# A change to a kernel

A Trainium2 kernel in Tile. Each change is traced through the code before it is run; then its result is given, and at the end why.

## The inputs

From the reference program:

~~~python
D_MODEL = 1024
BATCH = 1
SEQ = 512
DEPTH = 2
GRID_W = 64
CTX_LEN = 256
H_RET = 4
DK_RET = 64
DV_RET = 128
H_ATT = 8
KV_ATT = 2
HD_ATT = 64
H_M = 4
DK_M = 64
DV_M = 128
CHUNK = 128
Q_BLOCK = 128
D_FF = 2816
CONV_W = 3
ROPE_THETA = 10000.0
NORM_EPS = 1e-6
SPLIT_SIZES = (H_RET * DK_RET, H_RET * DK_RET, H_RET * DV_RET, H_RET * DV_RET,
               H_ATT * HD_ATT, KV_ATT * HD_ATT, KV_ATT * HD_ATT,
               H_M * DK_M, H_M * DK_M, H_M * DV_M, H_M * DV_M, 2 * H_M, 2 * H_M,
               3 * D_MODEL)
N_IN = sum(SPLIT_SIZES)
kernel_name = "hybrid_ret_gqa_mlstm_convffn_dit"
_drawn_inputs = setup_inputs
def setup_inputs(seed: int = 0) -> dict:
    key = jax.random.key(seed)
    ks = jax.random.split(key, 32)
    f32 = jnp.float32
    beta = (8.0 * DEPTH) ** -0.25
    nrm = lambda k, shape, sc: jax.random.normal(k, shape, f32) * sc
    f_off = sum(SPLIT_SIZES[:12])
    b_in = nrm(ks[7], (DEPTH, N_IN), 0.02).at[:, f_off:f_off + 2 * H_M].add(
        jnp.tile(jnp.linspace(3.0, 6.0, H_M, dtype=f32), 2))
    gamma = 1.0 - 2.0 ** (-5.0 - jnp.arange(H_RET, dtype=f32))
    ret_decay_logit = jnp.log(gamma / (1.0 - gamma))[None, None, :] + nrm(ks[8], (DEPTH, 2, H_RET), 0.1)
    return {
        "x": nrm(ks[0], (BATCH, SEQ, D_MODEL), 1.0),
        "c": nrm(ks[1], (BATCH, D_MODEL), 1.0),
        "ctx": nrm(ks[2], (BATCH, CTX_LEN, D_MODEL), 1.0),
        "c_ctx": nrm(ks[3], (D_MODEL,), 1.0),
        "w_mod": nrm(ks[4], (DEPTH, D_MODEL, 6 * D_MODEL), D_MODEL ** -0.5),
        "b_mod": nrm(ks[5], (DEPTH, 6 * D_MODEL), 0.01),
        "w_in": nrm(ks[6], (DEPTH, D_MODEL, N_IN), D_MODEL ** -0.5),
        "b_in": b_in,
        "ret_decay_logit": ret_decay_logit,
        "ret_gn_g": 1.0 + nrm(ks[9], (DEPTH, H_RET * DV_RET), 0.02),
        "attn_qn_g": 1.0 + nrm(ks[10], (DEPTH, HD_ATT), 0.02),
        "attn_kn_g": 1.0 + nrm(ks[11], (DEPTH, HD_ATT), 0.02),
        "mlstm_gn_g": 1.0 + nrm(ks[12], (DEPTH, H_M * DV_M), 0.02),
        "w_br_ret": nrm(ks[13], (DEPTH, H_RET * DV_RET, D_MODEL), (H_RET * DV_RET) ** -0.5 * beta),
        "w_br_att": nrm(ks[14], (DEPTH, H_ATT * HD_ATT, D_MODEL), (H_ATT * HD_ATT) ** -0.5 * beta),
        "w_br_mlstm": nrm(ks[15], (DEPTH, H_M * DV_M, D_MODEL), (H_M * DV_M) ** -0.5 * beta),
        "w_out": nrm(ks[16], (DEPTH, D_MODEL, D_MODEL), D_MODEL ** -0.5 * beta),
        "ln1_g": 1.0 + nrm(ks[17], (DEPTH, D_MODEL), 0.02),
        "ln1_b": nrm(ks[18], (DEPTH, D_MODEL), 0.02),
        "w_up": nrm(ks[19], (DEPTH, D_MODEL, 2 * D_FF), D_MODEL ** -0.5),
        "conv_w": nrm(ks[20], (DEPTH, CONV_W, 2 * D_FF), CONV_W ** -0.5),
        "conv_b": nrm(ks[21], (DEPTH, 2 * D_FF), 0.02),
        "w_down": nrm(ks[22], (DEPTH, D_FF, D_MODEL), D_FF ** -0.5 * beta),
        "ln2_g": 1.0 + nrm(ks[23], (DEPTH, D_MODEL), 0.02),
        "ln2_b": nrm(ks[24], (DEPTH, D_MODEL), 0.02),
    }
def setup_inputs(seed=0):
    import zlib
    import numpy as np
    out = dict(_drawn_inputs(seed))
    spreads = {}
    factors = {'ctx': 3.386,
     'b_mod': 6.553,
     'ret_gn_g': 35.625,
     'attn_qn_g': 25.604,
     'attn_kn_g': 26.205,
     'mlstm_gn_g': 51.679,
     'conv_b': 7.489}
    for name, (base, spread) in spreads.items():
        noise = np.random.default_rng([zlib.crc32(name.encode()), seed]).standard_normal(out[name].shape)
        drawn = base * np.exp(spread * noise) if base else spread * noise
        out[name] = __import__('jax').numpy.asarray(drawn.astype(out[name].dtype))
    for name, factor in factors.items():
        out[name] = (out[name] * factor).astype(out[name].dtype)
    return out
~~~

## The kernel

This version passes the check below. Parts that the changes do not touch are left out, as marked.

~~~python
import contextlib
import functools
import numpy as np
import concourse.bass as bass
import concourse.tile as tile
from concourse import mybir
F32 = mybir.dt.float32
F32R = mybir.dt.float32r
BF = mybir.dt.bfloat16
AF = mybir.ActivationFunctionType
OP = mybir.AluOpType
PSUM = bass.MemoryType.PSUM
DRAM = bass.MemoryType.DRAM
TCKW = dict(schedule_with_timeline_sim=True)
D = 1024
DEPTH = 2
SEQ = 512
CTX = 256
GRID_W = 64
D_FF = 2816
# ... lines 21 to 28 stand in the diff
O_LI, O_LF, O_G = 3840, 3848, 3856
FM_COLS = ([O_QM, O_QM + 128, O_KM, O_KM + 128] + [O_PM + 128 * i for i in range(4)]
# ... lines 31 to 37 stand in the diff
C_RF = C_MB + 128
C_COS = C_RF + 1024
C_SIN = C_COS + 256
C_POS = C_SIN + 256
C_ND = C_POS + 2
C_SM = C_ND + 4
C_END = C_SM + 8
def _constants():
    c = np.zeros((128, C_END), np.float32)
    p = np.arange(128, dtype=np.float32)
    c[:, C_ID:C_ID + 128] = np.eye(128)
    dif = p[None, :] - p[:, None]
    c[:, C_DF:C_DF + 128] = np.maximum(dif, 0)
    c[:, C_DB:C_DB + 128] = np.maximum(-dif, 0)
# ... lines 52 to 64 left out
    c[:, C_MF:C_MF + 128] = np.where(dif >= 0, 0, -1e30)
    c[:, C_MB:C_MB + 128] = np.where(dif <= 0, 0, -1e30)
# ... lines 67 to 69 left out
    tok = np.arange(SEQ)
    row = (tok // GRID_W).astype(np.float32)
    col = (tok % GRID_W).astype(np.float32)
    fr = (np.float32(10000.0) ** (-np.arange(16, dtype=np.float32) / np.float32(16))).astype(np.float32)
    cs = np.zeros((SEQ, 2, 2, 16), np.float32)
    sn = np.zeros((SEQ, 2, 2, 16), np.float32)
    for half, a in ((0, row), (1, col)):
        ang = (a[:, None] * fr[None, :]).astype(np.float32)
        cs[:, half, 0] = cs[:, half, 1] = np.cos(ang)
        sn[:, half, 0] = -np.sin(ang)
        sn[:, half, 1] = np.sin(ang)
    c[:, C_COS:C_COS + 256] = cs.reshape(4, 128, 64).transpose(1, 0, 2).reshape(128, 256)
    c[:, C_SIN:C_SIN + 256] = sn.reshape(4, 128, 64).transpose(1, 0, 2).reshape(128, 256)
    return c
def layout(inputs):
    f = {k: np.asarray(v) for k, v in inputs.items()}
    A = {}
    A["x"] = f["x"].reshape(SEQ, D)
    A["ctx"] = f["ctx"].reshape(CTX, D)
    A["cT"] = np.stack([f["c"].reshape(8, 128).T, f["c_ctx"].reshape(8, 128).T], axis=2)
    w = f["w_mod"].reshape(DEPTH, 2, 4, 128, 24, 256)
    A["wmod"] = w.transpose(0, 4, 1, 3, 2, 5).reshape(DEPTH, 24, 2, 128, 1024)
    A["bmodT"] = f["b_mod"].reshape(DEPTH, 6, 8, 128).transpose(0, 3, 1, 2).reshape(DEPTH, 128, 48)
    w_in, b_in = f["w_in"], f["b_in"]
    glb = np.zeros((DEPTH, 128), np.float32)
    for dst, src in ((0, O_LI), (32, O_LI + 4), (64, O_LF), (96, O_LF + 4)):
        glb[:, dst:dst + 4] = b_in[:, src:src + 4]
# ... lines 97 to 114 stand in the diff
    A["gnT"] = np.concatenate([f["mlstm_gn_g"].reshape(DEPTH, 4, 128).transpose(0, 2, 1),
                               f["ret_gn_g"].reshape(DEPTH, 4, 128).transpose(0, 2, 1)], 2)
    A["qkg"] = np.concatenate([f["attn_qn_g"], f["attn_kn_g"]], 1)
    dl = f["ret_decay_logit"]
    t = np.zeros((DEPTH, 128, 16), np.float32)
# ... lines 120 to 126 left out
    A["dlog"] = t
    for n in ("ln1_g", "ln1_b", "ln2_g", "ln2_b"):
        A[n] = f[n]
    A["cst"] = _constants()
    return {k: np.ascontiguousarray(v) for k, v in A.items()}
def bc(ap, dim, n):
    shape = list(ap.shape)
    shape.insert(dim, n)
    return ap.unsqueeze(dim).to_broadcast(shape)
class Mixer:
    def __init__(self):
        self.t = 0.0
        self.bg = []
        self.done = set()
    def cost(self, us):
        self.t += us
    def add(self, gen, need=()):
        self.bg.append([gen, set(need), 0.0])
    def step_bg(self, force):
        best = None
        for e in self.bg:
            if e[1] <= self.done:
# ... lines 149 to 179 left out
def _program(es, nc, tc, I, OUT):
    V, S, G, SP = nc.vector, nc.scalar, nc.gpsimd, nc.sync
    M = Mixer()
    def mm(out, lhsT, rhs, **kw):
        n = 1
        for d in out.shape[1:]:
            n *= d
        r = {F32: 1.7, BF: 0.43}.get(rhs.dtype, 0.425 if n >= 256 else 1.7)
        M.cost(n * r / 1e3)
        nc.tensor.matmul(out, lhsT, rhs, **kw)
# ... lines 190 to 192 left out
    cst = es.enter_context(tc.tile_pool(name="cst", bufs=1))
    wp = es.enter_context(tc.tile_pool(name="wp", bufs=2))
    xp = es.enter_context(tc.tile_pool(name="xp", bufs=1))
    sp = es.enter_context(tc.tile_pool(name="sp", bufs=1))
    psg = es.enter_context(tc.tile_pool(name="psg", bufs=3, space=PSUM))
    psp = es.enter_context(tc.tile_pool(name="psp", bufs=5, space=PSUM))
    dr = es.enter_context(tc.tile_pool(name="dr", bufs=1, space=DRAM))
    def St(name="s", dt=F32):
        return sp.tile([128, 774], dt, name=name, tag="S", bufs=16)
    def Ht(name="h", dt=F32):
        return sp.tile([128, 512], dt, name=name, tag="H", bufs=12)
    def Xt(name="xres"):
        return sp.tile([128, 6192], F32, name=name, tag="X", bufs=1)
    def stg(name="stg"):
        return wp.tile([128, 768], F32, name=name, tag="stg", bufs=3)
    def small(n, name="sm"):
        return sp.tile([128, 24], F32, name=name, tag="small", bufs=17)[:, :n]
    def pt(name="p"):
        return psp.tile([128, 512], F32, name=name, tag="p")
    def gt(name="g"):
        return psg.tile([128, 512], F32, name=name, tag="g")
    def ctile(shape, name, dt=F32, bufs=1):
        return cst.tile(shape, dt, name=name, tag=name, bufs=bufs)
    cT = ctile([128, 8, 2], "cT")
    with tc.high_priority():
        SP.dma_start(out=cT, in_=I["cT"])
    selm = ctile([128, 8], "selm")
    SP.dma_start(out=selm, in_=I["cst"][:, C_SM:C_SM + 8])
    bmodT = [ctile([128, 48], f"bmod{l}") for l in range(DEPTH)]
    modc = [ctile([128, 6, 8, 2], f"modc{l}") for l in range(DEPTH)]
    ident = ctile([128, 128], "ident")
    selh = ctile([128, 4, 128], "selh")
    rf = ctile([128, 2, 512], "rf")
    nd = ctile([128, 4], "nd")
    pos = ctile([128, 2], "pos")
    identb = ctile([128, 128], "identb", BF)
# ... lines 229 to 235 stand in the diff
    SP.dma_start(out=ident, in_=I["cst"][:, C_ID:C_ID + 128])
    def late_consts():
        SP.dma_start(out=bmodT[1], in_=I["bmodT"][1])
        SP.dma_start(out=selh, in_=I["cst"][:, C_SEL:C_SEL + 512])
        SP.dma_start(out=rf, in_=I["cst"][:, C_RF:C_RF + 1024])
        SP.dma_start(out=nd, in_=I["cst"][:, C_ND:C_ND + 4])
        SP.dma_start(out=pos, in_=I["cst"][:, C_POS:C_POS + 2])
        V.tensor_copy(identb, ident)
        m = Ht("maskf")
        SP.dma_start(out=m[:, :256], in_=I["cst"][:, C_MF:C_MF + 256])
        V.tensor_copy(maskb, m[:, :256])
    sc_ = ctile([128, 8, 38], "silc")
# ... lines 248 to 252 left out
    V.scalar_tensor_tensor(sc_[:, :, 6:8], ct_t.rearrange("p (a b) -> p a b", b=2), 1.0,
                           cth.rearrange("p (a b) -> p a b", b=2), op0=OP.add, op1=OP.mult)
    dr_x = dr.tile([6, 128, D], F32, name="dr_x")
    dr_g = dr.tile([24, 128, 768], F32, name="dr_g")
# ... lines 257 to 263 stand in the diff
        with tc.high_priority():
            M.wdma = SP.dma_start(out=raw[:, :n], in_=src)
        return raw
    def wblock(src, n=1024):
        raw = wload(src, n)
        h = wp.tile([128, 1024], F32R, name="wh", tag="wh", bufs=2)
        l = wp.tile([128, 1024], F32R, name="wl", tag="wl", bufs=2)
# ... lines 271 to 275 left out
    def flush_mod():
        if not mod_tail:
            return
        part = mod_tail[0][1]
        pm = pt("pm")
        for i in range(2):
            mm(pm[:, 8 * i:8 * i + 8], part[:, 128 * i:128 * i + 128], selm, start=True, stop=True)
        p4 = pm[:, :16].rearrange("p (k u s) -> p k u s", k=2, s=2)
        for u, ((l, idx, q), _) in enumerate(mod_tail):
            V.scalar_tensor_tensor(modc[l][:, idx, 2 * q:2 * q + 2], p4[:, :, u], 1.0 if idx in (1, 4) else 0.0,
                                   bc(bmodT[l][:, 8 * idx + 2 * q:8 * idx + 2 * q + 2], 2, 2), op0=OP.add, op1=OP.add)
        mod_tail.clear()
    def mod_unit(l, idx, q):
        u = len(mod_tail) % 4
        pp = pt("pp")
        for half in range(2):
            raw = wload(I["wmod"][l, idx * 4 + q, half]).rearrange("p (k n) -> p k n", k=4)
            for k in range(4):
                mm(pp[32 * k:32 * k + 32, :256], sc_[:, 4 * half + k, 6 - 2 * u:38 - 2 * u], raw[:, k, :],
                   start=(half == 0), stop=(half == 1))
        M.cost(-2.4)
# ... lines 297 to 303 stand in the diff
            V.tensor_tensor(part, pp[:, :256], part, op=OP.add)
        mod_tail.append(((l, idx, q), part))
    modq = [(0, i, q) for i in (2, 3, 4, 5) for q in range(4)] + [(1, i, q) for i in range(6) for q in range(4)]
    def tmod(l, idx, n=1):
        for _ in range(n):
            if modq and modq[0][:2] <= (l, idx):
                mod_unit(*modq.pop(0))
    def need_mod(l, idx):
        while modq and modq[0][:2] <= (l, idx):
            mod_unit(*modq.pop(0))
        if any(e[0][:2] <= (l, idx) for e in mod_tail):
            flush_mod()
    def gate_rows(rows, l, idx, nstream, key):
        need_mod(l, idx)
        pend = []
        for s in range(nstream):
            r = []
            rows.append(r)
            for hf in range(2):
                dg = Ht("dg")
                with tc.issue_after(M.xl.ins):
                    V.tensor_tensor(dg.rearrange("p (k f) -> p k f", k=4), bc(ident, 1, 4),
                                    bc(modc[l][:, idx, 4 * hf:4 * hf + 4, s], 2, 128), op=OP.mult)
                pend.append((r, dg))
        yield 4
        for r, dg in pend:
            p = pt("pgr")
            mm(p, ones, dg, start=True, stop=True)
# ... lines 332 to 335 left out
        M.done.add(key)
    def bc_rows(src):
        r = []
        for hf in range(2):
            t = Ht("lnrow")
            SP.dma_start(out=t, in_=src[512 * hf:512 * hf + 512].unsqueeze(0).to_broadcast([128, 512]))
# ... lines 342 to 345 left out
        V.tensor_scalar(t, var, scale, EPS, op0=OP.mult, op1=OP.add)
# ... lines 347 to 349 left out
    def stats(pieces):
        st = small(6 * len(pieces), "bst")
        for i, a in enumerate(pieces):
            V.bn_stats(st[:, 6 * i:6 * i + 6], a)
# ... lines 354 to 356 left out
    def to_xT(xn, t, xh, xl, mc, sidx, s, hfs=(0, 1)):
        cols = slice(128 * t, 128 * t + 128)
        for hf in hfs:
            p = pt("ptr")
# ... lines 361 to 372 left out
            S.copy(xh[:, 4 * hf:4 * hf + 4, cols], m3)
            M.xl = V.tensor_tensor(xl[:, 4 * hf:4 * hf + 4, cols], m3, xh[:, 4 * hf:4 * hf + 4, cols].bitcast(F32),
                                   op=OP.subtract)
    def new_xT():
        return (xp.tile([128, 8, 768], F32R, name="xh", tag="xh"), xp.tile([128, 8, 768], F32R, name="xl", tag="xl"))
    def fm(blk, xh, xl, segs, evac, nk=8, kb=0, co=0, w=128):
        h, l = blk
        n = nk * 3
        for a, b in segs:
            g = gt()
            i = 0
            for wt, xts in ((h, (xh, xl)), (l, (xh,))):
                for k in range(nk):
                    for xt in xts:
                        mm(g[:, :b - a], wt[:, k * w + co:k * w + co + 128], xt[:, kb + k, a:b], start=(i == 0), stop=(i == n - 1))
                        i += 1
# ... lines 389 to 415 stand in the diff
    def evac_bias(out, g, bcol, scale=1.0):
        S.activation(out, g, AF.Identity, bias=bcol, scale=scale)
    def head_norm(s3):
        st = small(24, "hst")
        mv = small(8, "hmv")
        for h in range(4):
            V.bn_stats(st[:, 6 * h:6 * h + 6], s3[:, h, :])
# ... lines 423 to 430 left out
    def readout(yn, br, c):
        gch = Ht("gch")
        SP.dma_start(out=gch, in_=dr_p[br][:, c].rearrange("p f t -> p (f t)"))
        p = pt("pyt")
        for h in range(4):
            tr(p[:, 128 * h:128 * h + 128], yn[:, 128 * h:128 * h + 128])
        V.tensor_tensor(gch, p, gch, op=OP.mult)
        SP.dma_start(out=dr_y[br][:, c].rearrange("p f t -> p (f t)"), in_=gch)
    def states(C, km, vt, dv, kdf, ca):
# ... lines 440 to 447 left out
        done = [1, 1]
# ... lines 449 to 451 left out
        def first(c):
            p = pt("pkt")
# ... lines 454 to 456 left out
            for d in range(2):
                V.tensor_tensor(kd[:, :, d, :], p[:, :256].rearrange("p (h e) -> p h e", h=4), bc(kdf(c, d), 2, 64),
# ... lines 459 to 502 left out
    def mlstm(l, tiles, qm, km, vm, chunks, nq):
# ... lines 504 to 509 left out
        V.scalar_tensor_tensor(xx[r, n], xx[r, n], 0.0, aa[r, n], op0=OP.min, op1=OP.subtract)
# ... lines 511 to 520 left out
        V.tensor_tensor(ea[r, n], li[r, n], bb[r, n], op=OP.subtract)
# ... lines 522 to 540 left out
        V.tensor_tensor(v6(ai[r, n]), bc(mp[r], 2, 128), v6(mx[r, n]), op=OP.subtract)
        S.activation(ai[r, n], ai[r, n], AF.Exp)
        G.memset(x2[:, n], 0.0)
        V.tensor_tensor(x2[r, n], bb[r, n], mx[r, n], op=OP.add)
# ... lines 545 to 548 left out
        V.tensor_tensor(car[r], mp[r], me[r], op=OP.subtract)
        S.activation(car[r], car[r], AF.Exp)
        yield 27
        for c0, nn in ((0, 4), (4, 2)):
# ... lines 553 to 643 left out
        M.done.add(f"m{l}")
    def ret_tables(l):
        dl = small(16, "dl")
        SP.dma_start(out=dl, in_=I["dlog"][l])
# ... lines 648 to 651 left out
        V.scalar_tensor_tensor(lg, dl, 0.0, a, op0=OP.min, op1=OP.subtract)
        qt = Ht("qt").rearrange("p (d j t) -> p d j t", d=2, j=2)
        mask = Ht("rmask").rearrange("p (h t) -> p h t", h=4)
        kt = ctile([128, 2, 4], "kt")
        cd = ctile([128, 4], "cd")
        pr = Ht("pr")
        SP.dma_start(out=pr[:, :256], in_=I["cst"][:, C_PF:C_PF + 256])
        df = Ht("df")
        SP.dma_start(out=df, in_=I["cst"][:, C_DF:C_DF + 512])
# ... lines 661 to 666 left out
        for d, o in ((0, mask), (1, e)):
            for h in range(4):
                S.activation(o[:, h], df[:, 128 * d:128 * d + 128], AF.Exp, scale=lg[:, 4 + 4 * d + h:5 + 4 * d + h])
            V.tensor_tensor(o, o, bc(df[:, 256 + 128 * d:384 + 128 * d], 1, 4), op=OP.mult)
        V.tensor_tensor(mask, mask, e, op=OP.add)
        return qt, mask, kt, cd
    def retention(l, chunks, nq):
        qt, mask, kt, cd = ret_tables(l)
        qr, kr, vr = [], [], []
        for i in range(2):
            t = St("kr")
            SP.dma_start(out=t[:, :768], in_=dr_q[2 + i])
# ... lines 679 to 685 stand in the diff
            SP.dma_start(out=t[:, :nq], in_=dr_q[i][:, :nq])
            qr.append(t)
        yield 11
        C = []
        yield from states(C, kr, vr, 128, lambda c, d: kt[:, d], lambda h, c: cd[:, h:h + 1])
        qd = []
        nch = nq // 128
        for h in range(4):
            j, r0 = h // 2, 64 * (h % 2)
            q = St("qdr")
            for d in range(2):
                V.tensor_tensor(q[64 * d:64 * d + 64, :nq].rearrange("p (c t) -> p c t", c=nch),
                                qr[j][r0:r0 + 64, :nq].rearrange("p (c t) -> p c t", c=nch),
                                bc(qt[r0:r0 + 64, d, j], 1, nch), op=OP.mult)
# ... lines 700 to 709 left out
        def stage_b(c, P_):
            cs = slice(128 * c, 128 * c + 128)
            po = pt("pO")
            for h in range(4):
                j, i = divmod(h, 2)
                mm(po[:, 128 * h:128 * h + 128], P_[:, 128 * h:128 * h + 128], vr[h][:, 128 * c:128 * c + 128],
                   start=True, stop=False)
                mm(po[:, 128 * h:128 * h + 128], qd[h][:, cs], C[j][c // 3][:, c % 3, i, :], start=False, stop=True)
# ... lines 718 to 721 left out
        for i, c in enumerate(chunks):
# ... lines 723 to 730 left out
        M.done.add(f"r{l}")
    def rope_tables(l):
        g = ctile([128, 2, 64], "qkg")
        SP.dma_start(out=g.rearrange("p a b -> p (a b)"), in_=I["qkg"][l].unsqueeze(0).to_broadcast([128, 128]))
        cs = Ht("cs")
        SP.dma_start(out=cs, in_=I["cst"][:, C_COS:C_COS + 512])
# ... lines 737 to 748 left out
    def attention(l, qtiles, ydir):
# ... lines 750 to 791 left out
        for c0, nn in ((4, 2), (0, 4)):
# ... lines 793 to 812 left out
        def stack(qn):
            p = pt("pqT")
            for j in range(4):
                tr(p[:, 128 * j:128 * j + 128], qn[:, 128 * j:128 * j + 128])
            Q = [Ht("Qe", F32R), Ht("Qo", F32R)]
            for i in range(2):
                a = slice(64 * i, 64 * i + 64)
                b = slice(64 - 64 * i, 128 - 64 * i)
                S.copy(Q[i][a], p[a])
                V.tensor_tensor(Q[i][b], p[a], Q[i][a].bitcast(F32), op=OP.subtract)
            return Q
# ... lines 824 to 861 left out
        def av(po, PTs, j, k0):
            for kt in range(k0, 6):
                for i in range(2):
                    gi = (2 * j + i) // 4
                    mm(po[64 * i:64 * i + 64, 128 * j:128 * j + 128],
# ... lines 867 to 872 left out
        Q = {qtiles[0]: stack(qn)}
# ... lines 874 to 877 left out
        for n in range(len(units) + 3):
# ... lines 879 to 892 left out
            if n >= 3:
                t, u = units[n - 3]
                if u % 2 == 1:
                    if u == 1:
                        po = pt("pAV")
                    av(po, (pts.pop(n - 4), pts.pop(n - 3)), u // 2, 0 if t < 4 else 4)
                    if u == 7:
# ... lines 900 to 905 left out
                        M.done.add(f"a{l}.{t}")
            if n < len(units) and units[n][1] == 7 and units[n][0] != qtiles[-1]:
                yield 2.0
                Q[tn] = stack(qn)
                yield 2.0
            else:
# ... lines 912 to 919 stand in the diff
            return I["x"][128 * t:128 * t + 128] if t < 4 else I["ctx"][128 * (t - 4):128 * (t - 4) + 128]
        return dr_x[t]
    def start_x(xh, xl):
        order = (4, 5, 0, 1, 2, 3)
        xts = {}
        def load(t):
            xt = xts[t] = [Ht("xt"), Ht("xt")]
            src = xsrc(0, t)
            for hf in range(2):
                SP.dma_start(out=xt[hf], in_=src[:, 512 * hf:512 * hf + 512])
# ... lines 930 to 941 left out
        for hf in range(2):
            if hf:
                yield "mods"
            for t in order:
                to_xT(xts[t], t, xh, xl, modc[0], 0, int(t >= 4), (hf,))
                M.done.add(f"x0.0.{t}.{hf}")
# ... lines 948 to 951 left out
    def finish(key, X, xslot, gname, bname, l, tiles, emit, xT=None, mc=None, sidx=0, mi=None):
        lg, lb = bc_rows(I[gname][l]), bc_rows(I[bname][l])
        prev = None
        def post(t, xn):
# ... lines 956 to 958 left out
            M.done.add(f"{key}.{t}")
        for t in tiles:
            yield f"{key}.acc{t}"
# ... lines 962 to 964 left out
            pc = [X[:, xslot(t), 512 * hf:512 * hf + 512] for hf in range(2)]
            mv = small(2, "mv")
            V.bn_aggr(mv, bst[:, t])
# ... lines 968 to 985 left out
            for hf in range(2):
                S.activation(xn[hf], pc[hf], AF.Identity, scale=r, bias=nb)
            prev = (t, xn)
            yield 7.0
# ... lines 990 to 1012 stand in the diff
        nq = 512 if last else 768
        qseg = LAT if last else ALL
        nqt = nq // 128
        chunks = tuple(range(nqt))
        xh, xl = xT
        bfm = ctile([128, 41], "bfm", bufs=2)
        SP.dma_start(out=bfm, in_=I["bfm"][l])
        bq = ctile([128, 41], "bq", bufs=2)
        V.tensor_scalar(bq, bfm, 0.125, None, op0=OP.mult)
        bh = ctile([128, 41], "bh", bufs=2)
        V.tensor_scalar(bh, bfm, 0.5, None, op0=OP.mult)
        gn = ctile([128, 8], "gn", bufs=2)
        SP.dma_start(out=gn, in_=I["gnT"][l])
        gnh = ctile([128, 8], "gnh", bufs=2)
        V.tensor_scalar(gnh, gn, 0.5, None, op0=OP.mult)
        conv = ctile([128, 2 * NF, 4], "conv")
# ... lines 1029 to 1110 stand in the diff
            km.append(t)
            if i:
                gl = []
                for a, b in ALL:
                    p = pt("pgl")
                    for c in range(a, b, 128):
                        tr(p[:, c - a:c - a + 128], glt[:, c:c + 128])
                    gl.append((p[:, :b - a], a, b))
                M.add(mlstm(l, mlstm_rows(gl, bfm), qm, km, vm, chunks, nq))
            yield from fm(wblock(I["wfm"][l, B_KM - 1 + i]), xh, xl, ALL,
                          lambda g, a, b: evac_bias(t[:, a:b], g, bq[:, B_KM + i:B_KM + i + 1], scale=0.125))
        for i in range(2):
            t = qm_[i]
            qm.append(t)
            yield from fm(wblock(I["wfm"][l, B_QM - 1 + i]), xh, xl, qseg,
                          lambda g, a, b: evac_bias(t[:, a:b], g, bfm[:, B_QM + i:B_QM + i + 1]))
        M.done.add("vm")
        def p_gate(br, f):
            col = (B_PM if br == 0 else B_PR) + f
            def ev(g, a, b):
                t = stg()
                n = b - a
                S.activation(t[:, :n], g, AF.Tanh, scale=0.5, bias=bh[:, col:col + 1])
                if br == 0:
                    V.tensor_scalar(t[:, :n], t[:, :n], 1.0, gnh[:, f:f + 1], op0=OP.add, op1=OP.mult)
                else:
                    u = stg()
                    V.tensor_scalar(u[:, :n], g, bfm[:, col:col + 1], gnh[:, 4 + f:5 + f], op0=OP.add, op1=OP.mult)
                    V.scalar_tensor_tensor(t[:, :n], t[:, :n], 1.0, u[:, :n], op0=OP.add, op1=OP.mult)
                SP.dma_start(out=dr_p[br][:, a // 128:b // 128, f, :], in_=t[:, :n].rearrange("p (c t) -> p c t", t=128))
            yield from fm(wblock(I["wfm"][l, col - 1]), xh, xl, qseg, ev)
        for f in range(4):
            yield from p_gate(0, f)
            tmod(0, 4)
        M.done.add("pm")
        for i in range(2):
            def ev(g, a, b):
                t = stg()
                evac_bias(t[:, :b - a], g, bq[:, B_KR + i:B_KR + i + 1], scale=0.125)
                SP.dma_start(out=dr_q[2 + i][:, a:b], in_=t[:, :b - a])
            yield from fm(wblock(I["wfm"][l, B_KR - 1 + i]), xh, xl, ALL, ev)
            tmod(0, 4)
        for i in range(2):
            def ev(g, a, b):
                t = stg()
                evac_bias(t[:, :b - a], g, bfm[:, B_QR + i:B_QR + i + 1])
# ... lines 1157 to 1170 stand in the diff
        for f in range(24):
            def ev(g, a, b):
                t = stg()
                S.activation(t[:, :b - a], g, AF.Tanh, scale=0.5, bias=bh[:, B_G + f:B_G + f + 1])
                SP.dma_start(out=dr_g[f][:, a:b], in_=t[:, :b - a])
            yield from fm(wblock(I["wfm"][l, B_G - 1 + f]), xh, xl, qseg, ev)
        yh, yl = new_xT()
        def yprep(bi):
            for k in range(4):
                t = stg()
                kk = 4 * (bi % 2) + k
                SP.dma_start(out=t[:, :nq].rearrange("p (c t) -> p c t", t=128), in_=dr_y[bi][:, :nqt, k, :])
# ... lines 1183 to 1189 left out
        def yatt_load(t):
            y = stg()[:, :512]
# ... lines 1192 to 1204 left out
        def merge(bi, segs):
            nonlocal zt
            gi0 = (16, 0, 8)[bi]
            lo, hi = segs[0][0], segs[-1][1]
            for q in range(4):
                blk = wblock(I["wbr"][l, bi, q])
                if bi == 0 and q == 1:
                    yprep(1)
                if bi == 1 and yold:
# ... lines 1214 to 1216 left out
                for i in range(2):
                    f = 2 * q + i
                    gs = stg()
# ... lines 1220 to 1222 left out
                    def ev(g, a, b):
                        z = zv(f, a, b)
                        if bi == 0:
                            V.scalar_tensor_tensor(z, split(gs[:, a:b]), 1.0, split(g), op0=OP.add, op1=OP.mult)
                        else:
                            V.scalar_tensor_tensor(gs[:, a:b], gs[:, a:b], 1.0, g, op0=OP.add, op1=OP.mult)
                            V.tensor_tensor(z, z, split(gs[:, a:b]), op=OP.add)
                    yield from fm(blk, yh, yl, segs, ev, nk=4, kb=4 * (bi % 2), co=128 * i, w=256)
                    if bi == 2:
# ... lines 1232 to 1241 left out
        xslot = (lambda t: t + 2 if t > 1 else t) if last else (lambda t: t)
        key = f"f{l}"
        lt = (0, 1, 2, 3) if last else (4, 5, 0, 1, 2, 3)
        hT = None
        X = None
        rows = []
# ... lines 1248 to 1251 left out
        yield from merge(0, qseg)
        ydir.append(yatt)
        yold.extend(t for t in chunks if f"a{l}.{t}" in M.done)
        yield from merge(1, qseg)
        assert not yold
        M.add(gate_rows(rows, l, 2, 1 if last else 2, f"g2{l}"))
        for pi, ats in enumerate(aparts):
            yield f"a{l}.{ats[-1]}"
            yield from merge(2, (asegs[pi],) if last else qseg)
            tlo = asegs[pi][0] if last else 0
            z_lhs = lambda k, t, lo: (zl if lo else zh)[k][:, 128 * t - tlo:128 * t - tlo + 128]
            if pi == 0:
                X = (zt if last else Xt())[:, :6144].rearrange("p (t c) -> p t c", t=6)
                yield f"g2{l}"
                hT = (yh, yl) if last else new_xT()
                M.add(finish(key, X, xslot, "ln1_g", "ln1_b", l, lt, None, hT, modc[l], 3, (l, 4, 1, 5, 1) if last else (0, 4, 1, 1, 2)), [f"a{l}"])
            for ts in ((ats,) if last else trips):
# ... lines 1269 to 1276 stand in the diff
        key2 = f"x{l + 1}"
        def conv3(jj, t, g, a, b, edge):
            S.activation(t[:, a:b], g, AF.Identity, bias=conv[:, jj, 3:4], scale=conv[:, jj, 1:2])
            V.scalar_tensor_tensor(t[:, a + 1:b], g[:, :b - a - 1], conv[:, jj, 0:1], t[:, a + 1:b], op0=OP.mult, op1=OP.add)
            V.scalar_tensor_tensor(t[:, a:b - 1], g[:, 1:b - a], conv[:, jj, 2:3], t[:, a:b - 1], op0=OP.mult, op1=OP.add)
# ... lines 1282 to 1287 left out
        edges = ctile([128, 2, GROUPS[0], 2], "edges") if last else None
        for gr, (go, gnum) in enumerate(zip(GOFF, GROUPS)):
            ah, al = [], []
            passes = [qseg]
            if gr == 0:
                passes = [((0, 256),), ((256, 512),)] if last else [((512, 768),), LAT]
            for pi, segs in enumerate(passes):
                if gr == 0:
                    for t in range(segs[0][0] // 128, segs[0][1] // 128):
                        yield f"{key}.{t}"
                for jn, j in enumerate(range(go, go + gnum)):
                    tt = []
                    lo, hi = segs[0][0], segs[-1][1]
                    cut = gr == 0 and last
                    for half, jj in enumerate((j, NF + j)):
                        t = stg("tc")
                        edge = edges[:, half, jn] if cut else None
                        yield from fm(wblock(I["wup"][l, jj]), hh, hl, segs,
                                      lambda g, a, b: conv3(jj, t, g, a, b, edge))
                        tt.append(t)
                        if gr and not last:
                            tmod(1, 1)
                    if cut:
                        lo, hi = (0, 255) if pi == 0 else (255, 512)
                    S.activation(tt[1][:, lo:hi], tt[1][:, lo:hi], AF.Silu)
                    V.tensor_tensor(tt[0][:, lo:hi], tt[0][:, lo:hi], tt[1][:, lo:hi], op=OP.mult)
                    if pi == 0:
                        ah.append(St("ah", F32R))
                        al.append(St("al", F32R))
                    ahi = S.copy(ah[jn][:, lo:hi], tt[0][:, lo:hi])
                    ali = V.tensor_tensor(al[jn][:, lo:hi], tt[0][:, lo:hi], ah[jn][:, lo:hi].bitcast(F32), op=OP.subtract)
                    if gr == 0 and pi == len(passes) - 1 and jn == gnum - 2:
                        rows = []
                        M.add(gate_rows(rows, l, 5, 1 if last else 2, f"g5{l}"))
            alh = lambda k, t, lo: (al if lo else ah)[k][:, 128 * t:128 * t + 128]
            final = gr == len(GROUPS) - 1
            if final:
                if last:
                    def emit(t, hf):
                        c = slice(512 * hf, 512 * hf + 512)
                        SP.dma_start(out=OUT[128 * t:128 * t + 128, c], in_=X[:, xslot(t), c])
                    M.add(finish(key2, X, xslot, "ln2_g", "ln2_b", l, lt, emit))
                else:
                    def emit(t, hf):
                        if hf:
                            SP.dma_start(out=dr_x[t], in_=X[:, xslot(t)])
                    nx = new_xT()
                    M.add(finish(key2, X, xslot, "ln2_g", "ln2_b", l, lt, emit, nx, modc[l + 1], 0, (1, 1, 1, 4, 2)))
            if gr == 0:
                yield f"g5{l}"
            kept = {}
            def keep(q, si, src):
                if (q, si) not in kept:
                    if len(kept) < 2:
# ... lines 1342 to 1348 stand in the diff
                            S.copy(h, raw[:, :n])
                        with tc.issue_after(ali.ins):
                            V.tensor_tensor(m, raw[:, :n], h.bitcast(F32), op=OP.subtract)
# ... lines 1352 to 1364 stand in the diff
            M.done -= {"vm", "pm", "qa"}
            yield from layer(l + 1, nx, key2)
    def top():
        xT = new_xT()
        sx = start_x(*xT)
        next(sx)
        for q in range(2):
            for i in (1, 0):
                mod_unit(0, i, q)
        flush_mod()
        M.add(sx)
        yield from layer(0, xT, "x0.0")
    M.run(top())
def kernel(**inputs):
    import concourse.bacc as _bacc
    from concourse.bass_utils import run_bass_kernel_spmd as _run
    A = layout(inputs)
    nc = _bacc.Bacc("TRN2", target_bir_lowering=False, num_devices=1)
    I = {k: nc.dram_tensor(f"in_{k}_dram", a.shape, mybir.dt.from_np(a.dtype), kind="ExternalInput").ap() for k, a in A.items()}
    out = nc.dram_tensor("out_0_dram", (1, SEQ, D), F32, kind="ExternalOutput").ap()
    with tile.TileContext(nc, **TCKW) as tc:
        program(nc, tc, I, out[0])
    r = _run(nc, [{f"in_{k}_dram": a for k, a in A.items()}], core_ids=[0])
    return r.results[0]["out_0_dram"]
~~~

## The check

Each version is built for the chip and then run in the instruction-level simulator with its race detector on. The run must end, and the outputs must be finite and agree with the reference within bounds. A version can fail by a data race, a semaphore race, a deadlock, NaN or inf, wrong values, a read of memory that it has not written, or a refusal by the build. The simulator fills memory that was never written with NaN and refuses most reads of bytes that still belong to an earlier tile. Tile gives a tile its slot at its first write; tiles of one tag take their slots in the order in which the code first writes them, while other ready work may be reordered; a deadlock over slots is found when the kernel is built.

## Change 1, to the kernel above

~~~diff
--- before.py
+++ after.py
@@ -21,8 +21,8 @@
 NF = D_FF // 128
 EPS = 1e-6
 ALPHA = (2.0 * DEPTH) ** 0.25
-GROUPS = (5, 5, 6, 6)
-GOFF = (0, 5, 10, 16)
+GROUPS = (4, 6, 6, 6)
+GOFF = (0, 4, 10, 16)
 O_QR, O_KR, O_VR, O_PR = 0, 256, 512, 1024
 O_QA, O_KA, O_VA = 1536, 2048, 2176
 O_QM, O_KM, O_VM, O_PM = 2304, 2560, 2816, 3328
@@ -31,7 +31,7 @@
            + [O_QR, O_QR + 128, O_KR, O_KR + 128] + [O_PR + 128 * i for i in range(4)]
            + [O_G + 128 * i for i in range(24)])
 B_GL, B_QM, B_KM, B_PM, B_QR, B_KR, B_PR, B_G = 0, 1, 3, 5, 9, 11, 13, 17
-TM_COLS = [O_VM, O_VM + 256, O_VR, O_VR + 256, O_QA, O_QA + 256, O_KA]
+TM_COLS = [O_VM, O_VR, O_QA]
 C_ID, C_DF, C_DB, C_TF, C_TB, C_PF, C_PB = [128 * i for i in range(7)]
 C_SEL = 7 * 128
 C_MF, C_MB = C_SEL + 512, C_SEL + 640
@@ -97,18 +97,18 @@
     fm = [w_in[:, :, c:c + 128] for c in FM_COLS]
     A["wfm"] = np.stack([b.reshape(DEPTH, 8, 128, 128).transpose(0, 2, 1, 3).reshape(DEPTH, 128, 1024) for b in fm], 1)
     A["bfm"] = np.stack([glb] + [b_in[:, c:c + 128] for c in FM_COLS], 2)
-    A["wtm"] = np.stack([w_in[:, :, c:c + 256].reshape(DEPTH, 2, 4, 128, 256).transpose(0, 1, 3, 2, 4)
-                         .reshape(DEPTH, 2, 128, 1024) for c in TM_COLS], 1)
-    vg = np.concatenate([w_in[:, :, TM_COLS[1]:TM_COLS[1] + 256], w_in[:, :, O_LI:O_LI + 16]], 2)
-    A["wvg"] = vg.reshape(DEPTH, 8, 128, 272).transpose(0, 2, 1, 3).reshape(DEPTH, 128, 2176)
-    A["btm"] = np.stack([b_in[:, c:c + 256] for c in TM_COLS], 1)
+    A["wtm"] = np.stack([w_in[:, :, c:c + 512].reshape(DEPTH, 4, 2, 128, 512).transpose(0, 1, 3, 2, 4)
+                         .reshape(DEPTH, 4, 128, 1024) for c in TM_COLS], 1)
+    kg = np.concatenate([w_in[:, :, O_KA:O_KA + 256], w_in[:, :, O_LI:O_LI + 16]], 2)
+    A["wkg"] = kg.reshape(DEPTH, 8, 128, 272).transpose(0, 2, 1, 3).reshape(DEPTH, 128, 2176)
+    A["btm"] = np.stack([b_in[:, c:c + 512] for c in TM_COLS + [O_KA]], 1)
     w = np.stack([f["w_br_mlstm"], f["w_br_ret"], f["w_br_att"]], 1).reshape(DEPTH, 3, 4, 128, 4, 256)
     A["wbr"] = w.transpose(0, 1, 4, 3, 2, 5).reshape(DEPTH, 3, 4, 128, 1024)
-    w = f["w_out"].reshape(DEPTH, 2, 4, 128, 4, 256)
-    A["wout"] = w.transpose(0, 4, 1, 3, 2, 5).reshape(DEPTH, 4, 2, 128, 1024)
+    w = f["w_out"].reshape(DEPTH, 4, 2, 128, 2, 512)
+    A["wout"] = w.transpose(0, 4, 1, 3, 2, 5).reshape(DEPTH, 2, 4, 128, 1024)
     w = f["w_up"].reshape(DEPTH, 8, 128, 2 * NF, 128)
     A["wup"] = w.transpose(0, 3, 2, 1, 4).reshape(DEPTH, 2 * NF, 128, 1024)
-    w = f["w_down"].reshape(DEPTH, NF, 128, 4, 256)
+    w = f["w_down"].reshape(DEPTH, NF, 128, 2, 512)
     A["wdn"] = w.transpose(0, 3, 2, 1, 4)
     A["convT"] = np.stack([f["conv_w"][:, i].reshape(DEPTH, 2 * NF, 128).transpose(0, 2, 1) for i in range(3)]
                           + [f["conv_b"].reshape(DEPTH, 2 * NF, 128).transpose(0, 2, 1)], 3).reshape(DEPTH, 128, 8 * NF)
@@ -229,7 +229,7 @@
     maskb = ctile([128, 2, 128], "maskb", BF)
     ones = ctile([128, 128], "ones")
     mhalf = ctile([128, 8], "mhalf")
-    bst = ctile([128, 6, 24], "bst")
+    bst = ctile([128, 6, 12], "bst")
     V.memset(ones, 1.0)
     G.memset(mhalf, -0.5)
     SP.dma_start(out=bmodT[0], in_=I["bmodT"][0])
@@ -257,7 +257,7 @@
     dr_p = [dr.tile([128, 6, 4, 128], F32, name=f"dr_p{i}") for i in range(2)]
     dr_y = [dr.tile([128, 6, 4, 128], F32, name=f"dr_y{i}") for i in range(3)]
     dr_q = [dr.tile([128, 768], F32, name=f"dr_q{i}") for i in range(4)]
-    dr_v = [dr.tile([128, 6, 128], F32, name=f"dr_v{i}") for i in range(4)]
+    dr_v = dr.tile([128, 6, 512], F32, name="dr_v")
     dr_a = dr.tile([6, 128, 768], F32, name="dr_a")
     def wload(src, n=1024):
         raw = wp.tile([128, 1024], F32, name="raw", tag="raw", bufs=5)
@@ -297,7 +297,7 @@
         if len(mod_tail) == 4:
             flush_mod()
         if u == 0:
-            part = wp.tile([128, 256], F32, name="part", tag="part", bufs=2)
+            part = wp.tile([128, 256], F32, name="part", tag="part", bufs=1)
             S.copy(part, pp[:, :256])
         else:
             part = mod_tail[0][1]
@@ -389,27 +389,23 @@
                     if i % 6 == 0:
                         yield
             evac(g[:, :b - a], a, b)
-    def tm(srcs, lhs, tiles, nks, evac, hook=None, w=256):
-        per = 512 // w
-        banks = [tiles[i:i + per] for i in range(0, len(tiles), per)]
-        gs = [None] * len(banks)
+    def tm(srcs, lhs, tiles, nks, evac, hook=None, w=512):
+        gs = [None] * len(tiles)
         tot = sum(nks)
         done = 0
-        for src, nk in zip(srcs, nks):
+        for si, (src, nk) in enumerate(zip(srcs, nks)):
             h, l = src() if callable(src) else wblock(src, nk * w)
-            for bi, ts in enumerate(banks):
+            for i, t in enumerate(tiles):
                 if hook:
-                    yield from hook(int(done > 0), ts)
-                if done == 0:
-                    gs[bi] = gt()
-                for i, t in enumerate(ts):
-                    for k, pi in [(k, pi) for k in range(nk) for pi in (0, 1)] + [(k, 2) for k in range(nk)]:
-                        mm(gs[bi][:, w * i:w * i + w], lhs(done + k, t, pi == 1), (l if pi == 2 else h)[:, w * k:w * k + w],
-                           start=(done + k == 0 and pi == 0 and i == 0),
-                           stop=(done + k == tot - 1 and pi == 2), skip_group_check=True)
-                    yield
+                    yield from hook(si, t)
+                if si == 0:
+                    gs[i] = gt() if i < 3 else pt("gx")
+                for k, pi in [(k, pi) for k in range(nk) for pi in (0, 1)] + [(k, 2) for k in range(nk)]:
+                    mm(gs[i][:, :w], lhs(done + k, t, pi == 1), (l if pi == 2 else h)[:, w * k:w * k + w],
+                       start=(done + k == 0 and pi == 0), stop=(done + k == tot - 1 and pi == 2))
+                yield
                 if done + nk == tot:
-                    evac(ts, gs[bi][:, :w * len(ts)].rearrange("p (t c) -> p t c", c=w))
+                    evac(t, gs[i][:, :w])
             done += nk
     def x_lhs(xh, xl):
         return lambda k, t, lo: (xl if lo else xh)[:, k, 128 * t:128 * t + 128]
@@ -679,7 +675,7 @@
             kr.append(t)
         for i in range(4):
             t = St("vr")
-            SP.dma_start(out=t[:, :768], in_=dr_v[i].rearrange("p c e -> p (c e)"))
+            SP.dma_start(out=t[:, :768].rearrange("p (c e) -> p c e", c=6), in_=dr_v[:, :, 128 * i:128 * i + 128])
             vr.append(t)
         for i in range(2):
             t = St("qr")
@@ -912,8 +908,8 @@
                 yield 3.5 if n < len(units) and units[n][0] < 4 else 2.8
         M.done.add(f"a{l}")
     def brow(l, i):
-        t = wp.tile([128, 256], F32, name="brow", tag="brow", bufs=1)
-        SP.dma_start(out=t, in_=I["btm"][l, i].unsqueeze(0).to_broadcast([128, 256]))
+        t = wp.tile([128, 512], F32, name="brow", tag="brow", bufs=1)
+        SP.dma_start(out=t, in_=I["btm"][l, i].unsqueeze(0).to_broadcast([128, 512]))
         return t
     def xsrc(l, t):
         if l == 0:
@@ -990,23 +986,13 @@
         if prev:
             post(*prev)
         M.done.add(f"{key}.end")
-    def accumulate(l, X, xslot, ts, g, q, rows, first, final):
-        hf, co = divmod(q, 2)
-        i = 0
-        while i < len(ts):
-            n = 1
-            while i + n < len(ts) and (ts[i + n] >= 4) == (ts[i] >= 4):
-                n += 1
-            t = ts[i]
-            tmp = stg()
-            t3 = tmp[:, :256 * n].rearrange("p (t c) -> p t c", c=256)
-            V.tensor_tensor(t3, g[:, i:i + n], bc(rows[int(t >= 4)][hf][:, 256 * co:256 * co + 256], 1, n), op=OP.mult)
-            xs = X[:, xslot(t):xslot(t) + n, 256 * q:256 * q + 256]
-            V.scalar_tensor_tensor(xs, xs, ALPHA if first else 1.0, t3, op0=OP.mult, op1=OP.add)
-            if final:
-                for u in range(t, t + n):
-                    V.bn_stats(bst[:, u, 6 * q:6 * q + 6], X[:, xslot(u), 256 * q:256 * q + 256])
-            i += n
+    def accumulate(l, X, xslot, t, g, q, rows, first, final):
+        tmp = stg()[:, :512]
+        V.tensor_tensor(tmp, g, rows[int(t >= 4)][q], op=OP.mult)
+        xs = X[:, xslot(t), 512 * q:512 * q + 512]
+        V.scalar_tensor_tensor(xs, xs, ALPHA if first else 1.0, tmp, op0=OP.mult, op1=OP.add)
+        if final:
+            V.bn_stats(bst[:, t, 6 * q:6 * q + 6], xs)
     LAT, ALL = ((0, 512),), ((0, 512), (512, 768))
     def layer(l, xT, key):
         last = l == DEPTH - 1
@@ -1029,82 +1015,67 @@
         SP.dma_start(out=conv.rearrange("p a b -> p (a b)"), in_=I["convT"][l])
         def tm_in(i, evac, tiles, hook=None):
             b = brow(l, i)
-            yield from tm([I["wtm"][l, i, 0], I["wtm"][l, i, 1]], x_lhs(xh, xl), tiles, (4, 4), lambda ts, g: evac(ts, g, b), hook)
+            yield from tm([I["wtm"][l, i, s] for s in range(4)], x_lhs(xh, xl), tiles, (2, 2, 2, 2),
+                          lambda t, g: evac(t, g, b), hook)
         xin = Xt("xin")
         vm = [xin[:, 774 * h:774 * h + 774] for h in range(4)]
         km_ = [xin[:, 3096 + 768 * i:3864 + 768 * i] for i in range(2)]
         qm_ = [xin[:, 4632 + 768 * i:5400 + 768 * i] for i in range(2)]
         for h in range(4):
             G.memset(vm[h].rearrange("p (c e) -> p c e", c=6)[:, :, 128:129], 1.0)
-        def ev_vm(i):
-            def ev(ts, g, b):
-                for hh in range(2):
-                    V.tensor_tensor(vm[2 * i + hh].rearrange("p (c e) -> p c e", c=6)[:, ts[0]:ts[0] + len(ts), 0:128],
-                                    g[:, :, 128 * hh:128 * hh + 128], bc(b[:, 128 * hh:128 * hh + 128], 1, len(ts)), op=OP.add)
-            return ev
+        vm4 = xin[:, :3096].rearrange("p (h c e) -> p h c e", h=4, c=6)
+        def ev_vm(t, g, b):
+            V.tensor_tensor(vm4[:, :, t, 0:128], g.rearrange("p (h e) -> p h e", h=4),
+                            b.rearrange("p (h e) -> p h e", h=4), op=OP.add)
         glt = St("glt")
         G.memset(glt[:, :768], 0.0)
-        def tm_vmg(tiles):
-            b = brow(l, 1)
-            put = ev_vm(1)
-            def ev(ts, g):
-                put(ts, g[:, :, 0:256], b)
-                V.tensor_copy(glt[:, 128 * ts[0]:128 * ts[0] + 128].rearrange("p (a e) -> p a e", a=4)[:, :, 0:4],
-                              g[:, 0, 256:272].rearrange("p (a e) -> p a e", a=4))
+        def tm_kg(tiles):
+            b = brow(l, 3)
+            def ev(t, g):
+                u = stg()[:, :256]
+                V.tensor_tensor(u, g[:, 0:256], b[:, 0:256], op=OP.add)
+                SP.dma_start(out=dr_a[t][:, 512:768], in_=u)
+                V.tensor_copy(glt[:, 128 * t:128 * t + 128].rearrange("p (a e) -> p a e", a=4)[:, :, 0:4],
+                              g[:, 256:272].rearrange("p (a e) -> p a e", a=4))
             cuts = (0, 816, 1632, 2176)
-            yield from tm([I["wvg"][l][:, a:b] for a, b in zip(cuts, cuts[1:])], x_lhs(xh, xl), tiles, (3, 3, 2), ev, w=272)
-        def ev_vr(i):
-            def ev(ts, g, b):
-                t = stg()
-                n = len(ts)
-                t3 = t[:, :256 * n].rearrange("p (t c) -> p t c", c=256)
-                V.tensor_tensor(t3, g, bc(b, 1, n), op=OP.add)
-                for hh in range(2):
-                    SP.dma_start(out=dr_v[2 * i + hh][:, ts[0]:ts[0] + n], in_=t3[:, :, 128 * hh:128 * hh + 128])
-            return ev
-        def ev_a(i):
-            def ev(ts, g, b):
-                t = stg()
-                n = len(ts)
-                t3 = t[:, :256 * n].rearrange("p (t c) -> p t c", c=256)
-                V.tensor_tensor(t3, g, bc(b, 1, n), op=OP.add)
-                c0 = (0, 256, 512)[i]
-                for ti in range(n):
-                    SP.dma_start(out=dr_a[ts[ti]][:, c0:c0 + 256], in_=t3[:, ti])
-            return ev
-        def first_tiles(hf, ts):
-            if not hf and ts[0] == 4:
+            yield from tm([I["wkg"][l][:, a:b] for a, b in zip(cuts, cuts[1:])], x_lhs(xh, xl), tiles, (3, 3, 2), ev, w=272)
+        def ev_vr(t, g, b):
+            u = stg()[:, :512]
+            V.tensor_tensor(u, g, b, op=OP.add)
+            SP.dma_start(out=dr_v[:, t], in_=u)
+        def ev_a(t, g, b):
+            u = stg()[:, :512]
+            V.tensor_tensor(u, g, b, op=OP.add)
+            SP.dma_start(out=dr_a[t][:, 0:512], in_=u)
+        def first_tiles(si, t):
+            hf = si // 2
+            if not si and t == 4:
                 mod_unit(0, 1, 2)
-            for t in ts:
-                yield f"{key}.{t}.{hf}"
-            if not hf and ts[0] == 4:
+            yield f"{key}.{t}.{hf}"
+            if not si and t == 5:
                 mod_unit(0, 0, 2)
-            if not hf and ts[0] == 2:
+            if not si and t == 1:
+                mod_unit(0, 1, 3)
+            if not si and t == 3:
                 mod_unit(0, 0, 3)
                 flush_mod()
                 with tc.issue_after(M.wdma.ins):
                     late_consts()
                 M.done.add("mods")
-            if not hf and ts[0] == 0:
-                mod_unit(0, 1, 3)
         if l == 0:
-            yield from tm_in(0, ev_vm(0), (4, 5, 0, 1, 2, 3), first_tiles)
-            for ts in ((4, 5, 0), (1, 2, 3)):
-                yield from tm_vmg(ts)
+            yield from tm_in(0, ev_vm, (4, 5, 0, 1, 2, 3), first_tiles)
         else:
             for t in (4, 5):
                 yield f"{key}.{t}"
-            for i in range(2):
-                yield from tm_in(2 + i, ev_vr(i), (4, 5))
+            yield from tm_in(1, ev_vr, (4, 5))
             for t in (0, 1):
                 yield f"{key}.{t}"
-            for i in range(2):
-                yield from tm_in(2 + i, ev_vr(i), (0, 1))
+            yield from tm_in(1, ev_vr, (0, 1))
             for t in (2, 3):
                 yield f"{key}.{t}"
-            yield from tm_in(0, ev_vm(0), (4, 5, 0, 1, 2, 3))
-            for ts in ((4, 5, 0), (1, 2, 3)):
-                yield from tm_vmg(ts)
+            yield from tm_in(0, ev_vm, (4, 5, 0, 1, 2, 3))
+        for ts in ((4, 5, 0), (1, 2, 3)):
+            yield from tm_kg(ts)
         qm, km = [], []
         for i in range(2):
             t = km_[i]
@@ -1157,14 +1128,13 @@
                 SP.dma_start(out=dr_q[i][:, a:b], in_=t[:, :b - a])
             yield from fm(wblock(I["wfm"][l, B_QR - 1 + i]), xh, xl, qseg, ev)
             tmod(0, 4)
-        for i in range(2):
-            yield from tm_in(2 + i, ev_vr(i), (2, 3) if l else (0, 1, 2, 3, 4, 5))
+        for ts in ((2, 3),) if l else ((4, 5, 0), (1, 2, 3)):
+            yield from tm_in(1, ev_vr, ts)
         for f in range(4):
             yield from p_gate(1, f)
         M.add(retention(l, chunks, nq), [f"m{l}"])
-        yield from tm_in(6, ev_a(2), (0, 1, 2, 3, 4, 5))
-        for i in (0, 1):
-            yield from tm_in(4 + i, ev_a(i), tuple(range(nqt)))
+        for ts in ((0, 1), (2, 3)) if l else ((4, 5, 0), (1, 2, 3)):
+            yield from tm_in(2, ev_a, ts)
         M.done.add("qa")
         ydir = []
         M.add(attention(l, chunks, ydir), [f"r{l}"])
@@ -1269,8 +1239,8 @@
                 for t in ts:
                     SP.dma_start(out=X[:, xslot(t)], in_=xsrc(l, t))
             for ts in ((ats,) if last else trips):
-                for q in range(4):
-                    yield from tm([I["wout"][l, q, 0], I["wout"][l, q, 1]], z_lhs, ts, (4, 4),
+                for q in range(2):
+                    yield from tm([I["wout"][l, q, s] for s in range(4)], z_lhs, ts, (2, 2, 2, 2),
                                   lambda tt, g: accumulate(l, X, xslot, tt, g, q, rows, True, True))
                 M.done.update(f"{key}.acc{t}" for t in ts)
         hh, hl = hT
@@ -1342,7 +1312,7 @@
                         kept[q, si] = wblock(src, src.shape[1])
                     else:
                         n = src.shape[1]
-                        o = 1536 * q + 1024 * si
+                        o = 3072 * q + 1024 * si
                         raw = wload(src, n)
                         h, m = (x.rearrange("p a b -> p (a b)")[:, o:o + n] for x in (hh, hl))
                         with tc.issue_after(ahi.ins):
@@ -1352,13 +1322,12 @@
                         kept[q, si] = h, m
                 return kept[q, si]
             for ts in (((0, 1), (2,), (3,)) if final and last else trips if final else (tuple(range(nqt)),)):
-                for q in range(4):
-                    n0 = gnum - 2
-                    srcs = [I["wdn"][l, q][:, go:go + n0].rearrange("p k c -> p (k c)"),
-                            I["wdn"][l, q][:, go + n0:go + gnum].rearrange("p k c -> p (k c)")]
+                for q in range(2):
+                    srcs = [I["wdn"][l, q][:, k:k + 2].rearrange("p k c -> p (k c)") for k in range(go, go + gnum, 2)]
                     if final and last:
                         srcs = [functools.partial(keep, q, si, src) for si, src in enumerate(srcs)]
-                    yield from tm(srcs, alh, ts, (n0, 2), lambda tt, g: accumulate(l, X, xslot, tt, g, q, rows, gr == 0, final))
+                    yield from tm(srcs, alh, ts, (2,) * len(srcs),
+                                  lambda tt, g: accumulate(l, X, xslot, tt, g, q, rows, gr == 0, final))
                 if final:
                     M.done.update(f"{key2}.acc{t}" for t in ts)
         if not last:
~~~

### Trace

1. Hunks in diff order.
- `GROUPS`/`GOFF` become 4,6,6,6 at 0,4,10,16.
- `TM_COLS` has three 512-wide blocks. `wtm`, `wkg` (was `wvg`), `btm`, `wout` and `wdn` are laid out again.
- `bst` shrinks to [128,6,12]; `dr_v` becomes one DRAM tile; `part` has bufs=1.
- `tm` uses one bank per token tile, the first three from tag "g", the rest from tag "p".
- `retention` loads `vr` from a strided `dr_v`; `brow` is 512 wide.
- `accumulate` handles one tile and 512 columns.
- `ev_vm`, `tm_kg`, `ev_vr`, `ev_a`, `first_tiles` and the call order are rewritten.
- `wout` runs as 2 q by 4 sources; `keep` has offset `3072 * q`; `wdn` sources hold two k-blocks each.

2. Layouts. `wtm`: reshape (D,4,2,128,512), transpose (0,1,3,2,4), so source s, block k, partition p holds row 256s+128k+p. `tm` with nks (2,2,2,2) calls `lhs(done + k, ...)` with done=0,2,4,6, which is k-tile 2s+k: the same row. `wout` gives [D, q, s, 128, k, 512] with the same row rule. `wdn` is [D,2,128,22,512]; slice k:k+2 is [128,1024]. `wkg` is 8 blocks of 272; cuts 816, 1632, 2176 give 3, 3, 2 blocks, and 816 = 3·272, 544 = 2·272. `btm` row 3 is columns 2048:2560, inside N_IN, with only the first 256 used. All agree.

3. Is every group size even, so that no source is short? 4, 6, 6, 6: the sources for go=4 are 4, 6, 8; for go=16 they are 16, 18, 20. `(2,) * len(srcs)` sums to gnum, so `tot - 1` is the true last block. GOFF+GROUPS ends at 22 = NF. `edges` takes 4 entries and jn runs 0..3. The gate rows trigger at jn == 2, which exists, and its generator is awaited by `yield f"g5{l}"`.

4. Accumulation flags. For tile i, source 0, the list begins (0,0), so `start` is true once, on the bank's first matmul. (1,0), (0,1), (1,1), (0,2), (1,2) follow without start. `stop` falls on k = last, pi = 2. No bank holds two groups, so the clearing of a whole bank by a start (the Trainium skill, PSUM page) harms no neighbour; the old shared-bank form needed `i == 0`, and this one does not. Width 512 fp32 is exactly 2 KiB, one bank.

5. Can the "p" tag lock up? It has 5 slots. Six-tile calls hold three `gx`. First call: order (4,5,0,1,2,3); banks g for 4,5,0 and p for 1,2,3. The hook runs before the bank of its own tile is written. At t=1, no `gx` is held; `mod_unit` needs `pp`. At t=3, two `gx` are held; `pp`, then `pm` in `flush_mod`, makes four. Afterwards three `gx` leave two slots for `ptr`. Does a `ptr` evacuation need a later `modc`? The hf=1 loop starts after `yield "mods"`, added after `flush_mod`, and hf=0 uses q 0,1 flushed in `top`. Thus every holder can finish on work written earlier.

6. The other six-tile calls: layer 1 `tm_in(0, ...)`, after `yield f"{key}.{t}"` for all six, so the finish generator has only its tail left; and layer 0 down groups 0 to 2, after the g5 rows and all `f0.t`. `tmod` sits in the up loops, outside `tm`. Layer 1 down groups 0 to 2 have four tiles, one `gx`. With attention or retention in the background the calls have three tiles or fewer (`ts` of kg, vr, qa, `trips`); `ats` for the last layer is defined in lines left out, but at most four latent tiles are split over parts. Heavy background users of "p" therefore never meet three held banks.

7. `part` with bufs=1. At u == 0 with four entries in `mod_tail`, `flush_mod` traces the matmuls that read the old part, then `S.copy(part, ...)` takes the slot. The flush needs `pm` while `pp` is held: two slots. For u = 1..3 the same tile is updated. `need_mod` clears the tail after its own reads. No reader of the old part follows the new first write.

8. Hook data. Source si reads k-tiles 2si and 2si+1; `hf = si // 2` gives 0,0,1,1, and `to_xT` with hf fills k 4hf..4hf+3. si=1 reads k 2,3, hf 0; si=2 reads k 4,5, hf 1. Right. Module order is (0,1,2), (0,0,2), (0,1,3), (0,0,3), as before, so `sc_` windows and the flush enumeration agree.

9. Evacuations. `vm4` splits 3096 = 4·6·129; `[:, :, t, 0:128]` is [128,4,128], matching g and b. Column 128 keeps the memset 1.0. One PSUM input with one SBUF input is legal on Vector. `tm_kg` writes `dr_a[t][:, 512:768]` and the gate columns 256:272 into `glt` at stride 32; all six tiles are covered before `tr(... glt ...)` in the km loop. `ev_a` writes 0:512 for all query tiles before "qa". In layer 1 the early `dr_a` write follows layer 0's attention reads in the trace, so Tile orders it.

10. `dr_v`: layer 0 writes t = 4,5,0 then 1,2,3; layer 1 writes (4,5), (0,1), then (2,3) before `M.add(retention...)`. The load `dr_v[:, :, 128 * i:...]` is [128,6,128] against `c=6` of 768. Head i is columns 128i, as O_VR demands. Every byte read is written.

11. `accumulate`: `rows[s][q]` is a 512-wide row for half q; X slice 512q. `bst[:, t, 6 * q:6 * q + 6]` fills all 12 entries that `bn_aggr(mv, bst[:, t])` reads. Counts per piece are equal at 512. The scalar `first` is true in gr 0 only, as needed.

12. `xin` in layer 1: the vm evacuation needs the X slot. Its previous reads, `emit` and the normalizing copies, are traced before the `key.3` wait ends, so the held banks do not block them.

13. `keep`: six pairs. (0,0) and (0,1) take the two "wh"/"wl" slots, and no later `wblock` follows in the last group. The others use o = 2048, 3072, 4096, 5120, each 1024 long, ending at 6144 = 8·768. There is no overlap or overrun. The writes into `hh` and `hl` come after the last up matmuls in trace order.

14. Space and tag "S". brow +1024 B, part −1024 B, bst −288 B, edges smaller: no growth. "S" holds at most 12 tiles per group; group 0 has 8, group 1 has 12, and the last four wait for group 0's down matmuls, which are traced earlier. No cycle.

15. Weighing: nothing found fails. The riskiest access is the long-held `gx` bank in tag "p" during the first call; it is closed by `if hf: yield "mods"` together with five slots against at most three held plus `pp` and `pm`. Left-out lines of the background generators keep a small doubt about a slot deadlock. The forecast is a pass.

Verdict before the run: it passes the check (chance of passing: 85 in 100).

### Result

The version passed the check. It also gave the right result on a Trainium2 chip.

## Why change 1 passed

A near version was refused by the build:

~~~text
ValueError: Not enough space for pool "sp" with 98.28125 kb per partition, max_allocated=0 in MemoryType.SB. There was 97.65625 kb per partition left
  Pool allocated at kernel.py:196
  line 1355, in kernel: program(nc, tc, I, out[0])
  line 177, in program: with ExitStack() as es:
~~~

From that version to this one:

~~~diff
--- before.py
+++ after.py
@@ -298,5 +298,5 @@
             flush_mod()
         if u == 0:
-            part = wp.tile([128, 256], F32, name="part", tag="part", bufs=2)
+            part = wp.tile([128, 256], F32, name="part", tag="part", bufs=1)
             S.copy(part, pp[:, :256])
         else:
~~~

The version could most easily have broken on SBUF space. The near version differs only in `bufs=2` against `bufs=1` for tag "part". Its message says that pool "sp" needs 98.28125 KiB per partition with 97.65625 KiB left: 640 bytes short. One [128, 256] fp32 slot is 1024 bytes per partition, so `bufs=1` leaves 384 bytes spare. The wider `brow` costs 1024 bytes, `bst` gives back 288 and `edges` a little. Halving `part` pays for `brow`. The rule, that the pools together must fit a partition, comes from the message.

One slot suffices. The code reuses `mod_tail[0][1]` for u = 1 to 3. At u == 0 with four entries, `flush_mod()` writes the matmuls that read the old part before `S.copy(part, pp[:, :256])` takes the slot, so there is no cycle.

The banks hold as well. A six-tile `tm` keeps three in "g" and at most three of five in "p". During the first call, `if hf: yield "mods"` keeps the second half of `to_xT` behind the modulation units that supply it. Each bank that `tm` fills holds one group with one start.

The trace in hindsight. Step 14 decides space: its byte deltas are right, but it never names the margin, 384 bytes by the message, and step 15 ranks only the "p" banks as risky. Step 7 rightly closes the single slot.

Step 4 is false in "(1,0), (0,1)": in (k, pi) the list runs (0,0), (0,1), (1,0), (1,1), (0,2), (1,2); the flags are unaffected.

Step 11 is false in "true in gr 0 only": every `wout` call also passes `True`.

Steps 5, 6 and 12 lean on left-out lines: the background generators, `aparts`, and the body of `finish`. The pass settles the slot-deadlock doubt of step 15 for this build.

To carry over. When a change widens a single-buffer tile in a nearly full SBUF, add up the byte changes of all pools, and for each tag cut to one buffer check that the old tile's last reader is written before the new first write.
